# A change to a kernel

A Trainium2 kernel in raw Bass. Each change is traced through the code before it is run; then its result is given, and at the end why.

## The inputs

From the reference program:

~~~python
D_MODEL = 2048
BATCH = 1
SEQ = 512
DEPTH = 1
DEC_BATCH = 8
DEC_SEQ = 4
PAST_LEN = 1024
PAGE_SIZE = 128
N_META = 16
HEAD_DIM = 64
ATTN_WIDTH = D_MODEL // 2
N_HEADS = ATTN_WIDTH // HEAD_DIM
N_KV_HEADS = 2
GROUP = N_HEADS // N_KV_HEADS
KV_WIDTH = N_KV_HEADS * HEAD_DIM
WINDOW = 128
BLOCK = WINDOW
CONV_CH = D_MODEL - ATTN_WIDTH
CONV_WIDTH = 31
MIX_WIDTH = ATTN_WIDTH + CONV_CH
IN_COLS = ATTN_WIDTH + 2 * KV_WIDTH + 2 * CONV_CH
D_FF = 5504
FFN_CONV_WIDTH = 3
LN_EPS = 1e-5
ALPHA = (2 * DEPTH) ** 0.25
BETA = (8 * DEPTH) ** -0.25
kernel_name = 'hymba_conformer_swa_sink_convffn_step'
_drawn_inputs = setup_inputs
def setup_inputs(seed: int = 0) -> dict:
    key = jax.random.key(seed)
    ks = jax.random.split(key, 24)
    def nrm(k, shape, scale):
        return jax.random.normal(k, shape, jnp.float32) * scale
    return {
        'x_prompt': nrm(ks[0], (BATCH, SEQ, D_MODEL), 1.0),
        'x_sample': nrm(ks[1], (DEC_BATCH, DEC_SEQ, D_MODEL), 1.0),
        'state_attn_k': nrm(ks[2], (DEPTH, DEC_BATCH, WINDOW, N_KV_HEADS, HEAD_DIM), 1.0),
        'state_attn_v': nrm(ks[3], (DEPTH, DEC_BATCH, WINDOW, N_KV_HEADS, HEAD_DIM), 1.0),
        'state_conv': nrm(ks[4], (DEPTH, DEC_BATCH, CONV_WIDTH - 1, CONV_CH), 0.5),
        'state_ffn_conv': nrm(ks[5], (DEPTH, DEC_BATCH, FFN_CONV_WIDTH - 1, 2 * D_FF), 1.0),
        'meta_tokens': nrm(ks[6], (N_META, D_MODEL), 1.0),
        'w_in': nrm(ks[7], (DEPTH, D_MODEL, IN_COLS), D_MODEL ** -0.5),
        'b_in': nrm(ks[8], (DEPTH, IN_COLS), 0.02),
        'attn_sinks': nrm(ks[9], (DEPTH, N_HEADS), 1.0),
        'conv_w': nrm(ks[10], (DEPTH, CONV_WIDTH, CONV_CH), CONV_WIDTH ** -0.5),
        'conv_b': nrm(ks[11], (DEPTH, CONV_CH), 0.02),
        'conv_ln_g': 1.0 + nrm(ks[12], (DEPTH, CONV_CH), 0.02),
        'conv_ln_b': nrm(ks[13], (DEPTH, CONV_CH), 0.02),
        'w_out': nrm(ks[14], (DEPTH, MIX_WIDTH, D_MODEL), MIX_WIDTH ** -0.5 * BETA),
        'b_out': nrm(ks[15], (DEPTH, D_MODEL), 0.02),
        'ln1_g': 1.0 + nrm(ks[16], (DEPTH, D_MODEL), 0.02),
        'ln1_b': nrm(ks[17], (DEPTH, D_MODEL), 0.02),
        'ffn_w_up': nrm(ks[18], (DEPTH, D_MODEL, 2 * D_FF), D_MODEL ** -0.5),
        'ffn_conv_w': nrm(ks[19], (DEPTH, FFN_CONV_WIDTH, 2 * D_FF), FFN_CONV_WIDTH ** -0.5),
        'ffn_conv_b': nrm(ks[20], (DEPTH, 2 * D_FF), 0.02),
        'ffn_w_down': nrm(ks[21], (DEPTH, D_FF, D_MODEL), D_FF ** -0.5 * BETA),
        'ln2_g': 1.0 + nrm(ks[22], (DEPTH, D_MODEL), 0.02),
        'ln2_b': nrm(ks[23], (DEPTH, D_MODEL), 0.02),
    }
def setup_inputs(seed=0):
    import zlib
    import numpy as np
    out = dict(_drawn_inputs(seed))
    spreads = {}
    factors = {'b_in': 2.712,
     'attn_sinks': 8.0,
     'conv_b': 6.563,
     'conv_ln_g': 8.0,
     'conv_ln_b': 8.0,
     'b_out': 3.197,
     'ln1_g': 2.787,
     'ln1_b': 2.713,
     'ffn_conv_b': 6.999,
     'ln2_g': 2.828,
     'ln2_b': 2.878}
    for name, (base, spread) in spreads.items():
        noise = np.random.default_rng([zlib.crc32(name.encode()), seed]).standard_normal(out[name].shape)
        drawn = base * np.exp(spread * noise) if base else spread * noise
        out[name] = __import__('jax').numpy.asarray(drawn.astype(out[name].dtype))
    for name, factor in factors.items():
        out[name] = (out[name] * factor).astype(out[name].dtype)
    return out
~~~

## The kernel

This version passes the check below. Parts that the changes do not touch are left out, as marked.

~~~python
from contextlib import ExitStack, contextmanager
import numpy as np
import concourse.bass as bass
from concourse import mybir
F32 = mybir.dt.float32
F32R = mybir.dt.float32r
BF16 = mybir.dt.bfloat16
ALU = mybir.AluOpType
ACT = mybir.ActivationFunctionType
AX = mybir.AxisListType
P = 128
D_MODEL = 2048
SEQ, N_META = 512, 16
DEC_B, DEC_T = 8, 4
N_PROMPT = SEQ + N_META
N_SAMPLE = DEC_B * DEC_T
TOK = N_PROMPT + N_SAMPLE
# ... lines 18 to 20 left out
D0 = N_META
# ... lines 22 to 27 left out
W_TOK, D_TOK = TOK - W0, TOK - D0
LN_CUT = (W_CUT, W_CUT, D_CUT)
KT = D_MODEL // P
# ... lines 31 to 36 left out
TAPS = 31
D_FF = 5504
FT = D_FF // P
# ... lines 40 to 49 left out
OUT_A = OUT0 + KT
UP0 = OUT_A + 2 * KT
N_PROD = 7
N_UP = N_PROD * FT
SLOTS = 3
HT = W_TOK // 2
# ... lines 56 to 62 left out
RAWS = 3
EARLY_ACTS = 6
BANK_OF = (4, 5, 6, 5, 4, 5, 6)
POS = (0, 2, 3, 4, 1, 5, 6)
N_OUT = 2 * KT
# ... lines 68 to 73 stand in the diff
PARAM_AT, _at = {}, 0
for _name, _size in PARAM_SIZES.items():
    PARAM_AT[_name] = _at
    _at += _size
# ... lines 78 to 92 left out
POOLED = KT - 2
# ... lines 94 to 96 left out
class Steps:
    def __init__(self, eng, sem):
        self.eng, self.sem, self.base, self.n = eng, sem, 0, 0
    def did(self, ins):
        ins.then_inc(self.sem, 1)
        self.n += 1
    def wait(self, back=0):
        self.eng.wait_ge(self.sem, self.base + self.n - back)
# ... lines 105 to 111 left out
        self.base, self.n = start + count * per, 0
def build(nc, dram):
    ctx = ExitStack()
    with ctx:
        base = (nc.sbuf_base + 63) // 64 * 64
        big = KT * TOK * 4
        def at(name, shape, dtype, offset):
            assert offset % 32 == 0 and offset + int(np.prod(shape[1:])) * 4 // (2 if dtype == BF16 else 1) \
                <= nc.sbuf_usable_end - base, name
            return nc.alloc_sbuf_tensor_at(name, shape, dtype, offset=base + offset)
        class Region:
            def __init__(self, start, end):
                self.at, self.end = start, end
            def __call__(self, name, shape, dtype=F32):
                size = int(np.prod(shape[1:])) * (2 if dtype == BF16 else 4)
                t = at(name, shape, dtype, self.at)
                self.at += (size + 31) // 32 * 32
# ... lines 129 to 138 stand in the diff
        attn_lo = at("attn_lo", [P, QT, TOK], F32R, r2 + big)
        conv_lo = at("conv_lo", [P, CT, TOK], F32R, r2 + big + big // 2)
        c_pre = at("c_pre", [P, CT, TOK], F32, r2 + big + big // 2)
        x_raw = at("x_raw", [P, KT, TOK], F32, r2 + big)
        early = Region(r2 + big // 2, r2 + big)
        small_hist = at("small_hist", [P, 4, P], F32, early.at)
        small_new = at("small_new", [P, 4, P], F32, early.at + 4 * P * 4)
# ... lines 146 to 176 left out
        ln_sum = keep("ln_sum", [P, TOK])
# ... lines 178 to 183 left out
        w_lo3 = at("w_lo3", [P, 1024], F32R, r2 + big + 4096)
        xn = at("xn", [P, 2, TOK], F32, left.at)
        raw_a11 = left("raw_a11", [P, 1024])
        sum_1 = left("sum_1", [P, 1024])
        sum_3 = left("sum_3", [P, 1024])
        act_raw = left("act_raw", [P, RAWS, TOK])
        ln_mu = at("ln_mu", [P, TOK], F32, left.at - 2 * TOK * 4)
        ln_rs = at("ln_rs", [P, TOK], F32, left.at - 3 * TOK * 4)
        tb = at("tb", [P, 2, TOK], F32, left.at - TOK * 4)
        sum_2 = left("sum_2", [P, 1024])
        p_one = left("p_one", [P, HT])
        raw_of = (raw_a11, sum_1, sum_3, sum_2)
        ln = Region(4 * big, comb_end)
        ln_shift1 = ln("ln_shift1", [P, TOK])
# ... lines 198 to 204 stand in the diff
        ln_rstd2 = ln2("ln_rstd2", [P, TOK])
        sq2 = ln2("sq2", [P, 2, TOK])
        ln_shifts, ln_sqs, ln_rstds, sqs = (None, ln_shift1, ln_shift2), (ln_sq1, ln_sq1, ln_sq2), (ln_rstd1, ln_rstd1, ln_rstd2), (sq1, sq1, sq2)
        ff = Region(r1, big)
# ... lines 209 to 211 left out
        u_two = ff("u_two", [P, HT])
        u_three = ff("u_three", [P, HT])
# ... lines 214 to 234 left out
        def bank(b, c0=0, c1=HT):
            return acc[:, b // 2, b % 2, c0:c1]
# ... lines 237 to 240 left out
        def act_part(t, lo):
            s = t % ACT_SLOTS
            return acts[:, POS[s // 4], (s % 4 * 2 + lo) * D_TOK:(s % 4 * 2 + lo + 1) * D_TOK]
        first_half, second_half = slice(W0, W0 + HT), slice(W0 + HT, TOK)
        half_cols = (first_half, second_half)
# ... lines 246 to 249 left out
        def out_lo(i):
            return w_lo[:, i % 3, :] if i % 3 < 2 else w_lo3[:, :]
        def out_raw(i):
# ... lines 253 to 258 stand in the diff
            for c, (t0, t1) in enumerate(K_CUT):
                for i in range(STEPS0):
                    yield c, None, i, t0 + 2 * i, min(2, t1 - t0 - 2 * i)
                for m in range(OUTER, KT):
                    for i, nk in enumerate(PARTS[c]):
# ... lines 264 to 266 left out
        def sem(name):
            return ctx.enter_context(nc.semaphore(name))
        x_loaded = [sem(f"x_loaded{i}") for i in range(KT // X_PART)]
        w_loaded = [sem("w_loaded0"), sem("w_loaded1")]
        out_in = [sem("out_in0"), sem("out_in1"), sem("out_in2")]
        par_loaded, att_loaded, hist_loaded, fst_loaded = sem("par_loaded"), sem("att_loaded"), sem("hist_loaded"), sem("fst_loaded")
        stored = sem("stored")
        states_stored = sem("states_stored")
        consts_set = sem("consts_set")
        hi_ready, lo_ready, half_used = sem("hi_ready"), sem("lo_ready"), sem("half_used")
        x_hi_ready, x_lo_ready = sem("x_hi_ready"), sem("x_lo_ready")
        k_ready, v_ready, v_turned, v_tok_ready = sem("k_ready"), sem("v_ready"), sem("v_turned"), sem("v_tok_ready")
        q_ready, q_copied, sig_ready, glu_ready, conv_done = sem("q_ready"), sem("q_copied"), sem("sig_ready"), sem("glu_ready"), sem("conv_done")
        scores_ready, negmax_ready, exp_ready, inv_ready, probs_ready = sem("scores_ready"), sem("negmax_ready"), sem("exp_ready"), sem("inv_ready"), sem("probs_ready")
        turned, turned_out, pv_ready, attn_hi_ready, attn_ready = sem("turned"), sem("turned_out"), sem("pv_ready"), sem("attn_hi_ready"), sem("attn_ready")
        small_scores, small_masked, small_negmax, small_exp, small_turned, small_probs = sem("small_scores"), sem("small_masked"), sem("small_negmax"), sem("small_exp"), sem("small_turned"), sem("small_probs")
        conv_summed, conv_sq_added, squared, stat_mm, stat_used = sem("conv_summed"), sem("conv_sq_added"), sem("squared"), sem("stat_mm"), sem("stat_used")
        var_ready, std_ready, centred, mean_off, scaled, xn_ready, cut_hi, ln_out = sem("var_ready"), sem("std_ready"), sem("centred"), sem("mean_off"), sem("scaled"), sem("xn_ready"), sem("cut_hi"), sem("ln_out")
# ... lines 285 to 291 stand in the diff
        x1_ready, x1_spilled, comb_hi, comb_ready, t_made = sem("x1_ready"), sem("x1_spilled"), sem("comb_hi"), sem("comb_ready"), sem("t_made")
        p1_copied, u2_made, u3_made = sem("p1_copied"), sem("u2_made"), sem("u3_made")
        c11_made, c12_made, c21_made, c22_made = sem("c11_made"), sem("c12_made"), sem("c21_made"), sem("c22_made")
        hist_in, saved = [sem("hist_in0"), sem("hist_in1")], [sem("saved0"), sem("saved1")]
        tap0_done, tap1_done, taps_done = [sem("tap0_gate"), sem("tap0_up")], [sem("tap1_gate"), sem("tap1_up")], [sem("taps_gate"), sem("taps_up")]
        silu_done, prod_done, act_spilled, states_out = sem("silu_done"), sem("prod_done"), sem("act_spilled"), sem("states_out")
        act_in, act_hi_made, act_made, resid_in = [sem(f"act_in{i}") for i in range(RAWS)], sem("act_hi_made"), sem("act_made"), sem("resid_in")
        down_in = [sem(f"down_in{i}") for i in range(4)]
        resid_scaled = sem("resid_scaled")
        acc_added, y_ready = sem("acc_added"), sem("y_ready")
        dve_step, act_step, pool_step = sem("dve_step"), sem("act_step"), sem("pool_step")
# ... lines 303 to 310 left out
        def _(sp):
            def load_x(i):
                sp.dma_start(x_raw[:, X_PART * i:X_PART * (i + 1), :], dram["xT"][:, X_PART * i:X_PART * (i + 1), :]).then_inc(x_loaded[i], 16)
            def load_half(n, slot, src, cols=1024, first=False):
                if not first:
                    sp.wait_ge(lo_ready, n - 1)
                sp.dma_start(stage[:, slot, 0:cols], src).then_inc(w_loaded[slot], 16)
# ... lines 318 to 338 left out
            def load_out(i):
# ... lines 340 to 343 left out
                src = ws[OUT_A + i % KT] if i < N_OUT else dram["w_up"][i - N_OUT]
# ... lines 345 to 353 left out
            def load_s1(f):
                sp.dma_start(sum_1[:, :], quarter(f, 2)).then_inc(s1_in, 16)
            def load_s3(f):
                sp.dma_start(sum_3[:, :], quarter(f, 0)).then_inc(s3_in, 16)
# ... lines 358 to 361 left out
            def spill(f, p):
                sp.wait_ge(prod_done, f + 1)
                sp.dma_start(dram["act_spill"][bass.ds(f, 1)].rearrange("a p t -> (a p) t"), prod_f[:, p, :]).then_inc(act_spilled, 16)
            def up_loads(f, p):
                sp.wait_ge(s2_made, f + 1)
                sp.wait_ge(up_lo, nth(f, 0))
                load_a11(f + 1)
                sp.wait_ge(up_lo, nth(f, 2))
                load_s1(f + 1)
                sp.wait_ge(up_lo, nth(f, 3))
                load_s3(f + 1)
                sp.wait_ge(up_lo, nth(f, 4))
# ... lines 374 to 377 left out
                sp.wait_ge(up_lo, nth(f, 5))
                load_a22(f + 1)
            load_a11(0)
            load_s1(0)
            for i in range(N_OUT - 4, N_PASS):
                load_out(i)
# ... lines 384 to 393 stand in the diff
            with sp.Fori(0, (FT - 4) // 3) as i:
                for b in range(3):
                    up_loads(i * 3 + (1 + b), b)
            for f in range(FT - 3, FT - 1):
                up_loads(f, (f - 1) % 3)
            def load_down(d, cols):
                sp.dma_start(raw_of[d % 4][:, 0:cols], dram["w_down"][d, :, 0:cols]).then_inc(down_in[d % 4], 16)
            last = N_PROD * (FT - 1)
            sp.wait_ge(s2_made, FT)
            sp.wait_ge(up_lo, last + 1)
            load_down(0, 1024)
            sp.wait_ge(up_lo, last + 3)
            load_down(1, 1024)
            sp.wait_ge(up_lo, last + 4)
            load_down(2, 1024)
            spill(FT - 2, (FT - 2) % 3)
            sp.wait_ge(up_lo, last + 7)
            load_down(3, 1024)
            for d, (c, m, i, t, nk) in enumerate(down_steps()):
                if d == 4:
                    spill(FT - 1, (FT - 1) % 3)
                    for a in range(2):
                        sp.wait_ge(saved[a], FT)
                    sp.dma_start(dram["o_sf"], f_state[:, :, :, :]).then_inc(states_out, 16)
                    sp.dma_start(dram["o_pf"], f_last[:, :, :, :]).then_inc(states_out, 16)
                if d == 8:
                    sp.wait_ge(act_spilled, 16 * FT)
                    sp.wait_ge(states_out, 32)
                    sp.dma_start(resid[:, :, D0:], dram["x1_spill"]).then_inc(resid_in, 16)
                if d >= 4:
                    sp.wait_ge(up_lo, N_UP + d - 3)
                    load_down(d, nk * P * (OUTER if m is None else 1))
            for k in range(0, KT, 2):
                sp.wait_ge(y_ready, k + 2)
                sp.dma_start(dram["yT"][:, k:k + 2, :], resid[:, k:k + 2, D0:]).then_inc(stored, 16)
            sp.wait_ge(stored, 16 * (6 + KT // 2))
        @block.tensor
        def _(pe):
            def half(n, slot, a, rhs_hi, rhs_lo, cut, k0=0, nk=8, first=True, last=True, ready=None):
                pe.wait_ge(lo_ready, n + 1)
                for k in range(nk):
# ... lines 435 to 438 left out
                    for q, (wt, x) in enumerate(terms):
# ... lines 440 to 590 left out
            def out_conv(i):
# ... lines 592 to 594 left out
                else:
                    pe.wait_ge(row_added, i - 3)
                pe.wait_ge(lo_ready, OUT_A + i + 1)
                for k in range(8):
                    if i == N_OUT - 1 and k == 4:
                        row_stats_begin()
                    w = slice(k * P, (k + 1) * P)
                    for q, (wt, x) in enumerate(((out_hi(i), conv_hi), (out_hi(i), conv_lo), (out_lo(i), conv_hi))):
                        mm = pe.matmul(bank(4 + m % 4), wt[:, w], x[:, k, half_cols[h]], start=k == 0 and q == 0, stop=k == 7 and q == 2)
                mm.then_inc(half_used, 1)
# ... lines 605 to 613 stand in the diff
                mean = row_term(2, resid[:, m, second_half], False, m == KT - 1)
                if m == KT - 1:
                    mean.then_inc(row_stat, 1)
                pe.wait_ge(row_squared, KT + m + 1)
                return row_term(3, sq1[:, m % 2, second_half], False, m == KT - 1)
# ... lines 619 to 623 left out
            stat(3, 0, ln_sum, W_CUT).then_inc(stat_mm, 1)
# ... lines 625 to 629 left out
            stat(3, 2, resid[:, 0, :], W_CUT).then_inc(shift_mm, 1)
            pe.wait_ge(attn_out, 2)
            out_attn(3)
            pe.wait_ge(var_ready, 1)
# ... lines 634 to 637 left out
                pe.wait_ge(attn_out, m - 3)
                out_attn(m)
            pe.wait_ge(ln_out, CT)
# ... lines 641 to 649 stand in the diff
                    mm = pe.matmul(acc[:, a, h, 0:c1 - c0], ones[:, 1, :], src[:, c0:c1], start=start, stop=stop)
                return mm
            def ln_stat_tile(which, i):
                pe.wait_ge(*tile_ready(which, POOLED + i))
                a = stat_term(0, resid[:, POOLED + i, :], LN_CUT[which], False, i == 1)
                if i == 1:
                    a.then_inc(stat_mm, 1)
                pe.wait_ge(squared, LN_BASE[which] + POOLED + i + 1)
                return stat_term(1, sqs[which][:, i, :], LN_CUT[which], False, i == 1)
            def ln_stats_begin(which):
                def f(k):
                    if k == 4:
                        pe.wait_ge(sum_added, 2 * POOLED)
# ... lines 663 to 673 left out
            def early_product(i, j):
                pe.wait_ge(up_lo, ORDER0[j])
                for k in range(8):
                    mm = up_row(out_hi(i), out_lo(i), j, k, j == 0 and k == 0, k == 7)
                mm.then_inc(up_used, 1)
            def up_product(f, j, n):
                pe.wait_ge(up_lo, nth(f, j))
                for k in range(8):
                    mm = up_row(whi(n), wlo(n), j, k, j < 3 and k == 0, k == 7)
                mm.then_inc(up_used, 1)
# ... lines 684 to 701 left out
            pe.wait_ge(row_added, 2 * KT)
            pe.wait_ge(comb_ready, KT)
            early_product(N_OUT, 0)
            pe.wait_ge(p1_copied, 1)
# ... lines 706 to 717 stand in the diff
                    up_block(i * 3 + (1 + b), N_PROD * (1 + b))
            for f in range(FT - 3, FT):
                up_block(f, N_PROD * f)
            def down_row(n, w, a, t, start, stop):
                hi, lo = act_part(t, 0), act_part(t, 1)
                for q, (wt, x) in enumerate(((whi(n), hi), (whi(n), lo), (wlo(n), hi))):
# ... lines 724 to 735 left out
            for d, (c, m, i, t, nk) in enumerate(down_steps()):
                n, (t0, t1) = N_UP + d, K_CUT[c]
                pe.wait_ge(up_lo, n + 1)
# ... lines 739 to 758 left out
        def _(act):
# ... lines 760 to 885 left out
            act.activation(small_new[0:N_SAMPLE, :, :].rearrange("p a b -> p (a b)"), acc[0:N_SAMPLE, 0, 1, :],
                           ACT.Copy).then_inc(small_turned, 1)
            act.activation(small_meta[0:N_META, :, :].rearrange("p a b -> p (a b)"), acc[0:N_META, 1, 0, 0:2 * P],
                           ACT.Copy).then_inc(small_turned, 1)
# ... lines 890 to 892 left out
            act.activation(attn_hi[:, :, N_PROMPT:TOK].rearrange("p j (s t) -> p s j t", s=DEC_B),
                           acc[:, 1, 1, 0:2 * P].rearrange("p (s j t) -> p s j t", s=DEC_B, j=QT), ACT.Copy).then_inc(attn_hi_ready, 1)
            act.activation(attn_hi[:, :, 0:N_META], acc[:, 1, 1, 2 * P:3 * P].rearrange("p (j t) -> p j t", j=QT),
                           ACT.Copy).then_inc(attn_hi_ready, 1)
            attn_part(j, QT + 1)
            def std(which):
                act.wait_ge(var_ready, LN_NTH[which] + 1)
                act.activation(ln_rstds[which][:, toks(which)], ln_rstds[which][:, toks(which)], ACT.Sqrt).then_inc(std_ready, 1)
            def mean_out(which, a, count):
                act.wait_ge(stat_mm, count)
                act.activation(halves(ln_mu[:, toks(which)]), AL(a, which), ACT.Copy).then_inc(stat_used, 1)
            def ln_tile(which, k, func, gain, bias, split):
# ... lines 905 to 910 left out
                act.activation(split[:, k, toks(which)], xn[:, i, toks(which)], ACT.Copy).then_inc(cut_hi, 1)
            def prep_out(i):
                act.wait_ge(out_in[i % 3], i // 3 * 16 + 16)
                act.wait_ge(half_used, OUT_A + i - (1 if i < 2 else 2))
                act.activation(out_hi(i), out_raw(i), ACT.Copy).then_inc(hi_ready if i < N_OUT else up_hi, 1)
            def row_square(i):
# ... lines 917 to 923 stand in the diff
                act.activation(ln_mu[:, half_cols[h]], bank(2 * h), ACT.Copy).then_inc(row_mu, 1)
            def row_dev(h):
                act.wait_ge(row_var, h + 1)
                act.activation(ln_rstd1[:, half_cols[h]], ln_rstd1[:, half_cols[h]], ACT.Sqrt).then_inc(row_std, 1)
            def x1_tile(h, k):
                r = resid[:, k, half_cols[h]]
                act.activation(r, r, ACT.Identity, scale=pcol("ln1_g", k), bias=pcol("ln1_b", k)).then_inc(x1_ready, 1)
            def comb_top(j, k, src):
                act.activation(prod_comb(j, k, 0), src, ACT.Copy).then_inc(comb_hi, 1)
            def first_rows(k):
                for t in range(2):
                    act.wait_ge(row_scaled, 2 * k + t + 1)
                    x1_tile(0, k + 8 * t)
                act.wait_ge(x1_ready, 2 * k + 2)
# ... lines 938 to 967 left out
            def square(which, ct, s):
# ... lines 969 to 973 left out
            def up_hi_of(n, src):
                act.activation(whi(n), src[:, :], ACT.Copy).then_inc(up_hi, 1)
            def slot_free(f, j):
                act.wait_ge(up_used, f * N_PROD + (j - 2))
# ... lines 978 to 983 left out
            def hi_s1(f, n):
                act.wait_ge(s1_summed, f * 16 + 16)
                up_hi_of(n, sum_1)
            def hi_s3(f, n):
                act.wait_ge(s3_summed, f * 16 + 16)
                up_hi_of(n, sum_3)
# ... lines 990 to 995 left out
            def hi_s4(f, n):
                act.wait_ge(s4_made, f + 1)
                up_hi_of(n, sum_2)
            row_mean(1)
            row_dev(1)
            act.wait_ge(half_used, UP0)
# ... lines 1002 to 1029 stand in the diff
                    act.wait_ge(prod_done, f)
                act.activation(tbuf[:, a, :], hbuf[:, a, 0:H_OUT], ACT.Identity, scale=pcol("ffn_w", f * 6 + 3 * a),
                               bias=pcol("ffn_b", f * 2 + a)).then_inc(tap0_done[a], 1)
            def tap0_up(f):
# ... lines 1034 to 1043 left out
            def up_first(f, n):
# ... lines 1045 to 1047 left out
                act.wait_ge(up_used, f * N_PROD + 1)
                act.activation(p_one[:, :], bank(4), ACT.Copy).then_inc(p1_copied, 1)
# ... lines 1050 to 1058 left out
                act.wait_ge(up_used, f * N_PROD + 5)
                act.wait_ge(taps_done[0], f)
                act.activation(hbuf[:, 0, 0:H_FIRST], bank(4, U0 - W0), ACT.Copy).then_inc(c11_made, 1)
            def up_next(f, n):
                hi_a11(f + 1, n + 7)
# ... lines 1064 to 1070 stand in the diff
            act.wait_ge(up_used, ORDER0[3])
            hi_s4(0, 6)
            up_next(0, 0)
            with act.Fori(0, (FT - 4) // 3) as i:
                for b in range(3):
                    up_first(i * 3 + (1 + b), N_PROD * (1 + b))
                    up_next(i * 3 + (1 + b), N_PROD * (1 + b))
            for f in range(FT - 3, FT - 1):
                up_first(f, N_PROD * f)
                up_next(f, N_PROD * f)
            def down_hi(d, cols):
                n = N_UP + d
                act.wait_ge(up_used, n - 2)
                act.wait_ge(down_in[d % 4], d // 4 * 16 + 16)
                act.activation(whi(n)[:, 0:cols], raw_of[d % 4][:, 0:cols], ACT.Copy).then_inc(up_hi, 1)
            def act_top(t, freed):
                act.wait_ge(act_in[t % RAWS], t // RAWS * 16 + 16)
                act.wait_ge(up_used, freed)
                act.activation(act_part(t, 0), act_raw[:, t % RAWS, 0:D_TOK], ACT.Copy).then_inc(act_hi_made, 1)
# ... lines 1090 to 1094 left out
            act.wait_ge(up_used, last + 1)
            act.activation(p_one[:, :], bank(4), ACT.Copy).then_inc(p1_copied, 1)
# ... lines 1097 to 1149 left out
        def _(dve):
# ... lines 1151 to 1169 left out
            def taps(j, k0, k1):
                for k in range(k0, k1):
                    out, src, w = tap_acc[:, k % 2, :], glu[:, k + W0:k + N_PROMPT], pcol("conv_w", j * TAPS + k)
# ... lines 1173 to 1332 left out
            def residual(ct):
# ... lines 1334 to 1345 left out
                st.wait()
                dve.wait_ge(half_used, OUT0 + ct + 1)
                dve.scalar_tensor_tensor(out=halves(r), in0=AW(a), scalar=pcol("b_out", ct), in1=halves(x), op0=ALU.add,
                                         op1=ALU.add).then_inc(attn_out, 1)
            def row_shift(ct):
                r = resid[:, ct, W0:]
                dve.wait_ge(attn_out, ct + 1)
                dve.tensor_tensor(r, r, ln_shift1[:, W0:], ALU.subtract).then_inc(row_shifted, 1)
            def shift(which, ct, ready):
                dve.wait_ge(*ready)
                r = tile(resid, ct, toks(which).start)
                dve.tensor_tensor(r, r, ln_shifts[which][:, toks(which)], ALU.subtract).then_inc(centred, 1)
            def prep_out(i):
# ... lines 1359 to 1362 left out
                dve.tensor_tensor(out_lo(i), out_raw(i), out_hi(i).bitcast(F32), ALU.subtract).then_inc(lo_ready if i < N_OUT else up_lo, 1)
            def row_add(i):
                m, r = i % KT, resid[:, i % KT, half_cols[i // KT]]
# ... lines 1366 to 1369 left out
                    dve.wait_ge(attn_out, m + 1)
                dve.tensor_tensor(r, r, bank(4 + m % 4), ALU.add).then_inc(row_added, 1)
            def row_variance(h):
# ... lines 1373 to 1392 stand in the diff
                dve.tensor_tensor(prod_comb(j, k, 1), src, prod_comb(j, k, 0).bitcast(F32), ALU.subtract).then_inc(comb_ready, 1)
            def first_low(k):
                comb_low(0, k, resid[:, k, first_half], 2 * k + 1)
                comb_low(4, k, resid[:, k + 8, first_half], 2 * k + 2)
# ... lines 1397 to 1427 left out
            def up_lo_of(n, src):
                dve.tensor_tensor(wlo(n), src[:, :], whi(n).bitcast(F32), ALU.subtract).then_inc(up_lo, 1)
            def low(f, j, n, src):
                dve.wait_ge(up_hi, nth(f, j))
                up_lo_of(n + j, src)
            def make_s2(f):
                dve.wait_ge(s1_summed, f * 16 + 16)
                dve.wait_ge(a11_in, f * 16 + 16)
                if not (isinstance(f, int) and f == 0):
                    dve.wait_ge(up_lo, f * N_PROD)
                dve.tensor_tensor(sum_2[:, :], sum_1[:, :], raw_a11[:, :], ALU.add).then_inc(s2_made, 1)
            def make_s4(f):
                dve.wait_ge(a12_in, f * 16 + 16)
                dve.wait_ge(up_lo, nth(f, 1))
                dve.tensor_tensor(sum_2[:, :], sum_2[:, :], raw_a12[:, :], ALU.add).then_inc(s4_made, 1)
            dve.wait_ge(row_added, 2 * KT)
# ... lines 1444 to 1472 stand in the diff
                return hbuf[:, a, H_FIRST:H_PROMPT], seqs(hbuf[:, a, H_PROMPT:H_COLS])[:, :, 2:H_SEQ]
            def c12(f):
                dve.wait_ge(up_used, f * N_PROD + 7)
# ... lines 1476 to 1480 left out
                dve.tensor_tensor(prompt, bank(6, 0, H_MID), u_two[:, 0:H_MID], ALU.add)
                dve.tensor_tensor(sample, seqs(bank(6, H_MID)), seqs(u_two[:, H_MID:]), ALU.add).then_inc(c12_made, 1)
            def c22(f):
# ... lines 1484 to 1489 left out
                dve.scalar_tensor_tensor(out=sample, in0=seqs(bank(6, H_MID)), scalar=-1.0, in1=seqs(u_three[:, H_MID:]), op0=ALU.mult,
                                         op1=ALU.subtract).then_inc(c22_made, 1)
            def c21(f):
                dve.wait_ge(up_used, f * N_PROD + 6)
                dve.scalar_tensor_tensor(out=hbuf[:, 1, 0:H_FIRST], in0=bank(5, U0 - W0), scalar=-1.0, in1=p_one[:, U0 - W0:], op0=ALU.mult,
                                         op1=ALU.subtract).then_inc(c21_made, 1)
            def u2(f):
                dve.wait_ge(up_used, nth(f, 1))
                dve.wait_ge(p1_copied, f + 1)
                dve.tensor_tensor(u_two[:, :], bank(5), p_one[:, :], ALU.add).then_inc(u2_made, 1)
            def u3(f):
                dve.wait_ge(up_used, nth(f, 3))
                dve.tensor_tensor(u_three[:, :], bank(5), p_one[:, :], ALU.add).then_inc(u3_made, 1)
# ... lines 1503 to 1626 left out
        def _(pool):
# ... lines 1628 to 1688 left out
            conv_sums(CT - 1, square=False)
# ... lines 1690 to 1694 left out
            def sums(which, ct, s):
# ... lines 1696 to 1698 left out
                pool.tensor_tensor(ln_sum[:, t], ln_sum[:, t], resid[:, bass.ds(ct, 1), t].rearrange("p a t -> p (a t)"),
                                   ALU.add).then_inc(sum_added, 1)
                pool.wait_ge(squared, ct + (LN_BASE[which] + 1))
# ... lines 1702 to 1744 stand in the diff
                pool.wait_ge(s1_in, f * 16 + 16)
                pool.dma_start(sum_1[:, :], quarter(f, 3), accum_op=ALU.add).then_inc(s1_summed, 16)
            def sum_s3(f):
                pool.wait_ge(s3_in, f * 16 + 16)
                pool.dma_start(sum_3[:, :], quarter(f, 2), accum_op=ALU.add).then_inc(s3_summed, 16)
            def seq(a):
                return hbuf[:, a, H_PROMPT:H_COLS].rearrange("p (s t) -> p s t", s=DEC_B)
            def kept(f, a):
                return f_state[:, bass.ds(f, 1), a, :].rearrange("p a (s t) -> p (a s) t", t=2)
# ... lines 1754 to 1772 left out
            def load_act(t):
                pool.wait_ge(act_spilled, 16 * t + 16)
                if t >= RAWS:
# ... lines 1776 to 1782 stand in the diff
            with pool.Fori(1, FT - 1) as f:
                up_block(f)
            f = FT - 1
# ... lines 1786 to 1793 left out
            load_act(RAWS + 2)
            save(f, 0, c12_made)
            for t in range(2 * RAWS, FT):
# ... lines 1797 to 1804 stand in the diff
                for s in range(2):
                    sums(2, i * 2 + s, s)
            pool.wait_ge(stat_used, 2)
# ... lines 1808 to 1891 left out
def kernel(**inputs):
# ... lines 1893 to 1896 left out
    dram = {n: nc.dram_tensor(n, a.shape, mybir.dt.from_np(a.dtype), kind="ExternalInput").ap() for n, a in arrays.items()}
    for n, shape in _OUTS.items():
        dram[n] = nc.dram_tensor(n, shape, F32, kind="ExternalOutput").ap()
    dram["x1_spill"] = nc.dram_tensor("x1_spill", (P, KT, D_TOK), F32, kind="Internal").ap()
    dram["act_spill"] = nc.dram_tensor("act_spill", (FT, P, D_TOK), F32, kind="Internal").ap()
# ... lines 1902 to 1915 left out
~~~

## The check

Each version is built for the chip and then run in the instruction-level simulator with its race detector on. The run must end, and the outputs must be finite and agree with the reference within bounds. A version can fail by a data race, a semaphore race, a deadlock, NaN or inf, wrong values, a read of memory that it has not written, or a refusal by the build. The simulator fills memory that was never written with NaN and refuses most reads of bytes that still belong to an earlier tile.

## Change 1, to the kernel above

~~~diff
--- before.py
+++ after.py
@@ -68,6 +68,8 @@
 N_PASS = N_OUT + 2
 ORDER0 = (1, 3, 4, 5, 2, 6, 7)
 ROWS_AT = (0, 1, 3, 4, 5, 7, 8, 10)
+GROUPS = 4
+ALL_COMB = KT + 5 * GROUPS
 PARAM_SIZES = dict(b_k=1, b_v=1, b_q=QT, b_g=CT, b_a=CT, conv_b=CT, cln_g=CT, cln_b=CT, b_out=KT,
                    ln1_g=KT, ln1_b=KT, ln2_g=KT, ln2_b=KT, ffn_b=2 * FT, ffn_w=2 * FT * FTAPS,
                    conv_w=CT * TAPS, sinks=QT * N_KV, sinks_small=6)
@@ -129,10 +131,12 @@
                 assert self.at <= self.end, (name, self.at, self.end)
                 return t
         r1, r2 = 0, 2 * big
+        flat = at("flat", [P, (nc.sbuf_usable_end - base) // 4], F32, 0)
         x_hi = at("x_hi", [P, KT, TOK], F32R, r1)
         x_lo = at("x_lo", [P, KT, TOK], F32R, r1 + big)
         resid = at("resid", [P, KT, TOK], F32, r1)
         comb = at("comb", [P, N_PROD, 8, 2, HT], F32R, r1 + big)
+        comb_sum = [at(f"comb_sum{j}", [P, 8, 2, HT], F32, r1 + big + POS[j] * 64 * HT) for j in range(N_PROD)]
         acts = at("acts", [P, N_PROD, 16 * HT], F32R, r1 + big)
         attn_hi = at("attn_hi", [P, QT, TOK], F32R, r2)
         conv_hi = at("conv_hi", [P, CT, TOK], F32R, r2 + big // 2)
@@ -198,7 +202,7 @@
         ln.at = 4 * big + 3328
         ln_sq1 = ln("ln_sq1", [P, 2, TOK])
         ln_rstd1 = ln("ln_rstd1", [P, TOK])
-        sq1 = ln("sq1", [P, 2, TOK])
+        sq1 = at("sq1", [P, 2, TOK], F32, r2)
         ln2 = Region(big + POS[4] * 64 * HT, big + (POS[4] + 1) * 64 * HT)
         ln_shift2 = ln2("ln_shift2", [P, TOK])
         ln_sq2 = ln2("ln_sq2", [P, 2, TOK])
@@ -253,6 +257,18 @@
             return stage[:, i % 3, :] if i % 3 < 2 else sum_3[:, :]
         def nth(f, j):
             return f * N_PROD + j + 1 if not (isinstance(f, int) and f == 0) else ORDER0[j]
+        def row_and_square(m, h):
+            square_at = r2 // 4 + (m % 2) * TOK
+            return bass.AP(tensor=flat, offset=m * TOK + half_cols[h].start,
+                           ap=[[(nc.sbuf_usable_end - base) // 4, P], [square_at - m * TOK, 2], [1, HT]])
+        def group_rows(g, t, h):
+            return resid[:, 2 * g + 8 * t:2 * g + 8 * t + 2, half_cols[h]]
+        def group_comb(j, g, b):
+            return comb[:, POS[j], 2 * g:2 * g + 2, b, :]
+        def group_sum(j, g):
+            return comb_sum[j][:, 2 * g:2 * g + 2, 1, :]
+        def twice(b):
+            return bank(b).unsqueeze(1).broadcast_to([P, 2, HT])
         def prod_comb(j, k, b):
             return comb[:, POS[j], k, b, :]
         def down_steps():
@@ -285,7 +301,7 @@
         shift_mm, shift_ready, sum_added = sem("shift_mm"), sem("shift_ready"), sem("sum_added")
         attn_out, row_shifted, row_added, row_squared, row_summed = sem("attn_out"), sem("row_shifted"), sem("row_added"), sem("row_squared"), sem("row_summed")
         row_stat, row_mu, row_var, row_std, row_rstd = sem("row_stat"), sem("row_mu"), sem("row_var"), sem("row_std"), sem("row_rstd")
-        row_off, row_scaled, row_off2, row_scaled2 = sem("row_off"), sem("row_scaled"), sem("row_off2"), sem("row_scaled2")
+        row_off, row_scaled = sem("row_off"), sem("row_scaled")
         a11_in, s1_in, s3_in, a12_in, a22_in = sem("a11_in"), sem("s1_in"), sem("s3_in"), sem("a12_in"), sem("a22_in")
         s1_summed, s3_summed, s2_made, s4_made = sem("s1_summed"), sem("s3_summed"), sem("s2_made"), sem("s4_made")
         up_hi, up_lo, up_used = sem("up_hi"), sem("up_lo"), sem("up_used")
@@ -384,10 +400,10 @@
             sp.wait_ge(up_lo, 1)
             load_s3(0)
             for k in range(8):
-                sp.wait_ge(x1_ready, KT + 2 * k + 2)
+                sp.wait_ge(x1_ready, KT + 4 * (k // 2) + 4)
                 sp.dma_start(dram["x1_spill"][:, k::8, :], resid[:, k::8, D0:]).then_inc(x1_spilled, 16)
             sp.wait_ge(x1_spilled, 128)
-            sp.wait_ge(comb_ready, 7 * 8)
+            sp.wait_ge(comb_ready, ALL_COMB)
             load_a12(0)
             load_a22(0)
             up_loads(0, None)
@@ -605,9 +621,9 @@
             def row_term(b, src, start, stop):
                 return pe.matmul(bank(b), ones[:, 1, :], src, start=start, stop=stop)
             def row_stats_begin():
-                pe.wait_ge(row_summed, 2 * (KT + POOLED))
-                row_term(2, ln_sum[:, second_half], True, False)
-                row_term(3, ln_sq1[:, 0, second_half], True, False)
+                pe.wait_ge(row_summed, KT + POOLED)
+                row_term(2, ln_sq1[:, 0, second_half], True, False)
+                row_term(3, ln_sq1[:, 1, second_half], True, False)
                 row_last(POOLED)
             def row_last(m):
                 pe.wait_ge(row_added, KT + m + 1)
@@ -641,9 +657,9 @@
             for i in range(N_OUT):
                 out_conv(i)
                 if i == KT + 1:
-                    pe.wait_ge(row_summed, 2 * KT)
-                    row_term(0, ln_sum[:, first_half], True, True).then_inc(row_stat, 1)
-                    row_term(1, ln_sq1[:, 0, first_half], True, True).then_inc(row_stat, 1)
+                    pe.wait_ge(row_summed, KT)
+                    row_term(0, ln_sq1[:, 0, first_half], True, True).then_inc(row_stat, 1)
+                    row_term(1, ln_sq1[:, 1, first_half], True, True).then_inc(row_stat, 1)
             row_last(KT - 1).then_inc(row_stat, 1)
             def stat_term(a, src, cut, start, stop):
                 for h, (c0, c1) in enumerate(cut):
@@ -706,12 +722,12 @@
             early_product(N_OUT + 1, 4)
             pe.wait_ge(up_lo, 4)
             for k in range(8):
-                pe.wait_ge(comb_ready, KT + 5 * k + 4)
+                pe.wait_ge(comb_ready, KT + 5 * (k // 2) + 4)
                 for j in (1, 2):
                     mm = up_row(whi(j), wlo(j), j, k, k == 0, k == 7)
                     if k == 7:
                         mm.then_inc(up_used, 1)
-            pe.wait_ge(comb_ready, 7 * 8)
+            pe.wait_ge(comb_ready, ALL_COMB)
             up_rest(0, 0, first=True)
             with pe.Fori(0, (FT - 4) // 3) as i:
                 for b in range(3):
@@ -917,7 +933,7 @@
                 m, t = i % KT, half_cols[i // KT]
                 act.wait_ge(row_added, i + 1)
                 if i >= 2:
-                    act.wait_ge(row_summed, 2 * i - 2)
+                    act.wait_ge(row_summed, i - 1)
                 act.activation(sq1[:, m % 2, t], resid[:, m, t], ACT.Square).then_inc(row_squared, 1)
             def row_mean(h):
                 act.wait_ge(row_stat, 2 * h + 1)
@@ -1002,28 +1018,31 @@
             act.wait_ge(up_used, 1)
             act.activation(p_one[:, :], bank(4), ACT.Copy).then_inc(p1_copied, 1)
             hi_s2(0, 1)
-            def second_rows(k):
+            def second_rows(g):
+                act.wait_ge(row_scaled, KT + 2 * g + 2)
                 for t in range(2):
-                    act.wait_ge(row_scaled2, 2 * k + t + 1)
-                    x1_tile(1, k + 8 * t)
+                    for k in (2 * g, 2 * g + 1):
+                        x1_tile(1, k + 8 * t)
+            def group_top(j, g, src):
+                act.activation(group_comb(j, g, 0), src, ACT.Copy).then_inc(comb_hi, 1)
+            def group_tops(g):
+                act.wait_ge(x1_ready, KT + 4 * g + 4)
+                group_top(6, g, group_rows(g, 1, 1))
+                for n, j in enumerate((2, 3, 1, 5)):
+                    act.wait_ge(t_made, 4 * g + n + 1)
+                    group_top(j, g, group_sum(j, g))
             second_rows(0)
-            for k in range(8):
-                act.wait_ge(x1_ready, KT + 2 * k + 2)
-                comb_top(6, k, resid[:, k + 8, second_half])
-                act.wait_ge(t_made, 4 * k + 3)
-                comb_top(2, k, bank(7))
-                comb_top(1, k, bank(0))
-                comb_top(3, k, bank(1))
-                if k == 0:
-                    act.wait_ge(up_lo, 2)
-                    hi_s1(0, 2)
-                if k == 4:
-                    act.wait_ge(up_used, 2)
-                    hi_s3(0, 3)
-                if k < 7:
-                    second_rows(k + 1)
-                act.wait_ge(t_made, 4 * k + 4)
-                comb_top(5, k, bank(7))
+            second_rows(1)
+            act.wait_ge(up_lo, 2)
+            hi_s1(0, 2)
+            group_tops(0)
+            second_rows(2)
+            group_tops(1)
+            second_rows(3)
+            act.wait_ge(up_used, 2)
+            hi_s3(0, 3)
+            group_tops(2)
+            group_tops(3)
             def tap0(f, a):
                 act.wait_ge(hist_in[a], f + 1)
                 if not (isinstance(f, int) and f == 0):
@@ -1064,7 +1083,7 @@
                 slot_free(f, 8)
                 hi_s2(f + 1, n + 8)
             act.wait_ge(x1_spilled, 128)
-            act.wait_ge(comb_ready, 7 * 8)
+            act.wait_ge(comb_ready, ALL_COMB)
             act.wait_ge(up_used, ORDER0[2])
             hi_a22(0, 5)
             act.activation(hbuf[:, 0, 0:H_FIRST], bank(4, U0 - W0), ACT.Copy).then_inc(c11_made, 1)
@@ -1373,20 +1392,22 @@
                 t = half_cols[h]
                 dve.wait_ge(row_stat, 2 * h + 2)
                 dve.wait_ge(row_mu, h + 1)
-                st.did(dve.tensor_tensor(ln_sq1[:, 1, t], bank(2 * h), ln_mu[:, t], ALU.mult))
+                st.did(dve.tensor_tensor(ln_sum[:, t], bank(2 * h), ln_mu[:, t], ALU.mult))
                 st.wait()
-                st.did(dve.tensor_tensor(ln_rstd1[:, t], bank(2 * h + 1), ln_sq1[:, 1, t], ALU.subtract))
+                st.did(dve.tensor_tensor(ln_rstd1[:, t], bank(2 * h + 1), ln_sum[:, t], ALU.subtract))
                 st.wait()
                 dve.tensor_scalar(ln_rstd1[:, t], ln_rstd1[:, t], 0.0, LN_EPS, ALU.max, ALU.add).then_inc(row_var, 1)
             def row_inverse(h):
                 t = half_cols[h]
                 dve.wait_ge(row_std, h + 1)
-                dve.reciprocal(ln_rs[:, t] if h else bank(1), ln_rstd1[:, t]).then_inc(row_rstd, 1)
+                dve.reciprocal(bank(2 * h + 1), ln_rstd1[:, t]).then_inc(row_rstd, 1)
             def first_scale(k):
                 dve.wait_ge(row_rstd, 1)
-                for t in range(2):
+                rows = [resid[:, k + 8 * t, first_half] for t in range(2)]
+                for r in rows:
+                    dve.tensor_tensor(r, r, bank(0), ALU.subtract).then_inc(row_off, 1)
+                for t, r in enumerate(rows):
                     dve.wait_ge(row_off, 2 * k + t + 1)
-                    r = resid[:, k + 8 * t, first_half]
                     dve.tensor_tensor(r, r, bank(1), ALU.mult).then_inc(row_scaled, 1)
             def comb_low(j, k, src, count):
                 dve.wait_ge(comb_hi, count)
@@ -1444,29 +1465,46 @@
             make_s2(0)
             row_variance(1)
             row_inverse(1)
-            for k in range(8):
-                b11, b12 = resid[:, k, first_half], resid[:, k, second_half]
-                b21, b22 = resid[:, k + 8, first_half], resid[:, k + 8, second_half]
-                dve.wait_ge(x1_ready, KT + 2 * k + 2)
-                dve.wait_ge(comb_ready, KT + 5 * k)
-                dve.tensor_tensor(bank(7), b11, b12, ALU.subtract).then_inc(t_made, 1)
-                dve.tensor_tensor(bank(1), b22, b12, ALU.subtract).then_inc(t_made, 1)
-                dve.wait_ge(t_made, 4 * k + 1)
-                dve.scalar_tensor_tensor(out=bank(0), in0=bank(7), scalar=-1.0, in1=b22, op0=ALU.mult, op1=ALU.subtract).then_inc(t_made, 1)
-                comb_low(6, k, b22, KT + 5 * k + 1)
-                comb_low(2, k, bank(7), KT + 5 * k + 2)
-                comb_low(3, k, bank(1), KT + 5 * k + 4)
-                dve.wait_ge(t_made, 4 * k + 3)
-                dve.wait_ge(comb_ready, KT + 5 * k + 2)
-                dve.scalar_tensor_tensor(out=bank(7), in0=bank(0), scalar=-1.0, in1=b21, op0=ALU.mult, op1=ALU.subtract).then_inc(t_made, 1)
-                comb_low(1, k, bank(0), KT + 5 * k + 3)
-                if k == 0:
-                    low(0, 1, 0, sum_2)
-                if k == 1:
-                    low(0, 2, 0, sum_1)
-                if k == 5:
-                    low(0, 3, 0, sum_3)
-                comb_low(5, k, bank(7), KT + 5 * k + 5)
+            def norm(g):
+                dve.wait_ge(row_rstd, 2)
+                for t in range(2):
+                    r = group_rows(g, t, 1)
+                    dve.tensor_tensor(r, r, twice(2), ALU.subtract).then_inc(row_off, 1)
+                for t in range(2):
+                    r = group_rows(g, t, 1)
+                    dve.wait_ge(row_off, KT + 2 * g + t + 1)
+                    dve.tensor_tensor(r, r, twice(3), ALU.mult).then_inc(row_scaled, 1)
+            def sums_of(g):
+                b11, b12, b21, b22 = group_rows(g, 0, 0), group_rows(g, 0, 1), group_rows(g, 1, 0), group_rows(g, 1, 1)
+                t_of = {j: group_sum(j, g) for j in (1, 2, 3, 5)}
+                dve.wait_ge(x1_ready, KT + 4 * g + 4)
+                dve.tensor_tensor(t_of[2], b11, b12, ALU.subtract).then_inc(t_made, 1)
+                dve.tensor_tensor(t_of[3], b22, b12, ALU.subtract).then_inc(t_made, 1)
+                dve.wait_ge(t_made, 4 * g + 1)
+                dve.scalar_tensor_tensor(out=t_of[1], in0=t_of[2], scalar=-1.0, in1=b22, op0=ALU.mult, op1=ALU.subtract).then_inc(t_made, 1)
+                dve.wait_ge(t_made, 4 * g + 3)
+                dve.scalar_tensor_tensor(out=t_of[5], in0=t_of[1], scalar=-1.0, in1=b21, op0=ALU.mult, op1=ALU.subtract).then_inc(t_made, 1)
+            def lows_of(g):
+                dve.wait_ge(t_made, 4 * g + 4)
+                for n, j in enumerate((6, 2, 3, 1, 5)):
+                    src = group_rows(g, 1, 1) if j == 6 else group_sum(j, g)
+                    dve.wait_ge(comb_hi, KT + 5 * g + n + 1)
+                    dve.tensor_tensor(group_comb(j, g, 1), src, group_comb(j, g, 0).bitcast(F32), ALU.subtract).then_inc(comb_ready, 1)
+            norm(0)
+            norm(1)
+            low(0, 1, 0, sum_2)
+            sums_of(0)
+            norm(2)
+            sums_of(1)
+            lows_of(0)
+            low(0, 2, 0, sum_1)
+            norm(3)
+            sums_of(2)
+            lows_of(1)
+            sums_of(3)
+            lows_of(2)
+            low(0, 3, 0, sum_3)
+            lows_of(3)
             def seqs(ap):
                 return ap.rearrange("p (s t) -> p s t", s=DEC_B)
             def second(a):
@@ -1702,43 +1740,23 @@
                 q = ln_sqs[which][:, 0, t]
                 pool.tensor_tensor(q, q, sqs[which][:, s, t], ALU.add).then_inc(sum_added, 1)
             def row_sums(i):
-                m, t = i % KT, half_cols[i // KT]
-                pool.wait_ge(row_added, i + 1)
+                m, h = i % KT, i // KT
+                pool.wait_ge(row_squared, i + 1)
                 if i:
-                    pool.wait_ge(row_summed, 2 * i)
-                pool.tensor_tensor(ln_sum[:, t], ln_sum[:, t], resid[:, m, t], ALU.add).then_inc(row_summed, 1)
-                pool.wait_ge(row_squared, i + 1)
-                q = ln_sq1[:, 0, t]
-                pool.tensor_tensor(q, q, sq1[:, m % 2, t], ALU.add).then_inc(row_summed, 1)
-            def clear(which):
-                st.did(pool.memset(ln_sum[:, :], 0.0))
-                st.did(pool.memset(ln_sqs[which][:, 0, :], 0.0))
-                st.wait()
+                    pool.wait_ge(row_summed, i)
+                total = ln_sq1[:, :, half_cols[h]]
+                pool.tensor_tensor(total, total, row_and_square(m, h), ALU.add).then_inc(row_summed, 1)
             pool.wait_ge(stat_mm, 2)
-            clear(1)
+            pool.wait_ge(var_ready, 1)
+            st.did(pool.memset(ln_sq1[:, :, :], 0.0))
+            st.wait()
             for i in range(KT + POOLED):
                 row_sums(i)
-                if KT + 2 <= i < KT + 10:
-                    k = i - (KT + 2)
-                    pool.wait_ge(row_mu, 1)
-                    for t in range(2):
-                        r = resid[:, k + 8 * t, first_half]
-                        pool.tensor_tensor(r, r, ln_mu[:, first_half], ALU.subtract).then_inc(row_off, 1)
-                if i == KT + 12:
+                if i == KT + 10:
                     pool.wait_ge(s1_in, 16)
                     pool.dma_start(sum_1[:, :], dram["w_up"][3], accum_op=ALU.add).then_inc(s1_summed, 16)
-            pool.wait_ge(row_mu, 2)
-            for k in range(8):
-                rows = [resid[:, k + 8 * t, second_half] for t in range(2)]
-                for r in rows:
-                    pool.tensor_tensor(r, r, ln_mu[:, second_half], ALU.subtract).then_inc(row_off2, 1)
-                pool.wait_ge(row_rstd, 2)
-                for t, r in enumerate(rows):
-                    pool.wait_ge(row_off2, 2 * k + t + 1)
-                    pool.tensor_tensor(r, r, ln_rs[:, second_half], ALU.mult).then_inc(row_scaled2, 1)
-                if k == 1:
-                    pool.wait_ge(s3_in, 16)
-                    pool.dma_start(sum_3[:, :], dram["w_up"][2], accum_op=ALU.add).then_inc(s3_summed, 16)
+            pool.wait_ge(s3_in, 16)
+            pool.dma_start(sum_3[:, :], dram["w_up"][2], accum_op=ALU.add).then_inc(s3_summed, 16)
             def quarter(f, q):
                 return dram["w_up"][bass.ds(f * 4 + q, 1)].rearrange("a p c -> (a p) c")
             def sum_s1(f):
@@ -1776,7 +1794,7 @@
                     pool.wait_ge(act_made, t - RAWS + 1)
                 pool.dma_start(act_raw[:, t % RAWS, 0:D_TOK], dram["act_spill"][t]).then_inc(act_in[t % RAWS], 16)
             pool.wait_ge(x1_spilled, 128)
-            pool.wait_ge(comb_ready, 7 * 8)
+            pool.wait_ge(comb_ready, ALL_COMB)
             pool.dma_start(f_state[:, :, :, :], dram["ffn_hist"]).then_inc(fst_loaded, 16)
             pool.wait_ge(fst_loaded, 16)
             up_block(0, first=True)
@@ -1797,8 +1815,9 @@
                 load_act(t)
             pool.wait_ge(act_made, FT)
             pool.wait_ge(up_used, N_UP + PER_K)
-            pool.wait_ge(row_stat, 4)
-            clear(2)
+            st.did(pool.memset(ln_sum[:, :], 0.0))
+            st.did(pool.memset(ln_sq2[:, 0, :], 0.0))
+            st.wait()
             for ct in range(SHIFT_LATE):
                 sums(2, ct, ct % 2)
             with pool.Fori(2, POOLED // 2) as i:
~~~

### Trace

1. Hunks in order.
- Constants: `GROUPS = 4`, `ALL_COMB = 16 + 20 = 36`.
- Memory: `flat` (fp32 view of SBUF from offset 0), `comb_sum[j]` (fp32 views of the comb slots), and `sq1` moved from region `ln` to `r2`.
- Helpers: `row_and_square`, `group_rows`, `group_comb`, `group_sum`, `twice`.
- Semaphores: `row_off2` and `row_scaled2` go.
- SP: x1 spills wait per pair of k; `ALL_COMB` replaces 56.
- PE: row statistics come from `ln_sq1` slots 0 and 1, `row_summed` counts are halved, and comb waits become `KT + 5 * (k // 2) + 4`.
- ACT: `row_square` reuse count; `second_rows`/`group_tops` by group.
- DVE: variance scratch becomes `ln_sum`, rstd goes to banks 1 and 3, and DVE does the mean subtraction, the scaling and the grouped sums and lows.
- Pool: one add per row, memset of both `ln_sq1` slots after `var_ready`, normalisation removed, DMA sums moved, `clear` inlined.

2. Addresses. `big` = 16·560·4 = 35840, so `r2` = 71680. `sq1` takes 71680..76160. Comb slots start at 35840, 64·HT bytes each. HT is at most 280, so slots 0 and 1 end at or below 71680. Can `comb_low(0, ...)` or `comb_low(4, ...)` hit `sq1` while rows are still being squared? POS[0]=0 and POS[4]=1, so no, whatever HT is.

3. `sq1` over `attn_hi`. `row_square(0)` waits `row_added` 1, hence `out_conv(0)`. PE issues that after all `out_attn` calls, and the Trainium skill's page on TensorE says matmuls complete in program order. The last attention reads of `attn_hi` are therefore over. `sqs[0]` also names `sq1`; whether the convolution norm squares into it lies in left-out lines. No printed line shows such a write.

4. `sq1` against slot 2 (j=1). `sums_of(0)` writes `comb_sum[1]` rows 0 and 1 there. DVE has by then passed `row_variance(1)`, which waits `row_stat` 4; that is incremented by the last matmul, which reads `sq1`. PE had waited `row_summed` 30, so Pool's reads are ordered too. This closes.

5. `row_and_square(m, h)`. For m=0 the step is 17920; for m=1, 17920+560−560 = 17920; for m=13, 18480−7280 = 11200. All fit the signed 16-bit step described in the Trainium skill's SBUF page, and the partition comes from dim 0 with one row's step. Offset `m*TOK + start` is the resid row since r1=0; adding the step gives `sq1[m%2]` at the same start. The output `ln_sq1[:, :, half]` has shape [P,2,HT], equal to the input. Both are in SBUF, legal for Pool.

6. Row sums. Each trip waits `row_squared` i+1, which ACT increments after waiting `row_added` i+1, so the resid read is ordered as well. The self wait `row_summed` i orders the accumulator. `row_square(i)` overwrites the slot used by i−2, whose sum is `row_summed` = i−1: exactly the new wait. For i=2 it waits 1; for i=16 it waits 15; for i=30, 29; for i=31, 30. PE waits 16 for the first half and 30 for the second, then adds rows 14 and 15 itself.

7. Initialisation. `ln_sq1` slot 1 is now an accumulator and is zeroed with slot 0. Could the convolution norm still use slot 1 as scratch? Pool waits `stat_mm` 2 and `var_ready` 1, and the latter marks that variance as ready. The row variance now uses `ln_sum`; its PE reads precede the row statistics, so `row_stat` orders that overwrite. The final Pool memset of `ln_sum` follows `act_made` FT, which depends on DVE work long after `row_variance(1)`. Dropping `row_stat` 4 there opens nothing.

8. Banks. Bank 0 holds the first mean, bank 1 the mean square and then rstd; banks 2 and 3 likewise. `row_inverse` overwrites bank 1 or 3 after `row_std`, which follows `row_var`, so the variance read is finished. ACT copied bank 0 or 2 before `row_mu`, which DVE waited for. PE writes banks 4 to 7 in `out_conv` and 4 to 6 in the products, so no PE access meets DVE in banks 0 to 3. `twice` gives [P,2,HT] with a step of 0, one PSUM input beside one SBUF input, within the one-PSUM-input rule.

9. DVE hazards. The skill's VectorE page says a same-engine read after write needs a semaphore. `first_scale(k)` subtracts two rows, then waits `row_off` 2k+1 and 2k+2: k=7 ends at 16. `norm(g)` waits 16+2g+t+1; g=0 gives 17 and 18, g=3 gives 23 and 24. `row_scaled` reaches 16 and then 16+2g+2, matching `second_rows`. `norm` waits `row_rstd` 2 before reading bank 3.

10. x1 counts. `second_rows(g)` adds four, so g=0 ends at 20 and g=3 at 32. SP waits 20 for k=0,1 and 32 for k=6,7; rows k and k+8 are both in the group. This closes.

11. Sums. `t_made` order is j=2, 3, 1, 5. `t_of[1]` waits 4g+1, `t_of[5]` waits 4g+3. ACT copies j=2,3,1,5 after 4g+1..4g+4. `lows_of` waits `comb_hi` 16+5g+n+1 in the order 6,2,3,1,5, as ACT increments. Its output is the same byte range as its fp32 input, element for element, and ACT's read of it is complete. PE at k=0 waits 20 (j=6,2,3,1 ready), at k=7 waits 35; both cover j=1 and 2. The total is 36.

12. Could an early sum hit live data in slots 3 to 6? `conv_hi` and `conv_lo` are last read by `out_conv`, behind `row_stat` 4. `w_lo3` at 111616 is read by `early_product(32, 0)`; every `x1_ready` of the second half follows ACT's `up_used` 1. `ln_sq1` and `ln_rstd1` in slot 6 are dead once `row_rstd` is 2.

13. Deadlock search. DVE: norm 0, norm 1, `low(0,1)`, sums 0, norm 2, sums 1, lows 0, `low(0,2)`, norm 3, sums 2, lows 1, sums 3, lows 2, `low(0,3)`, lows 3. `low(0,1)` needs `up_hi` 3 from `hi_s2`, issued before `second_rows(0)`. ACT then needs norm 0 and 1, `up_lo` 2 and `s1_summed`, sums 0, norm 2, sums 1, norm 3: all reached without a cycle. `low(0,2)` needs `hi_s1`, issued before `group_tops(0)`. `hi_s3` needs `up_used` 2 and `s3_summed`; PE's early product needs neither. `group_tops(2)` needs sums 2, whose x1 comes from `second_rows(2)`. PE waits `up_lo` 4, made by `low(0,2)`.

14. Pool DMAs. At i=26 Pool waits `s1_in`; SP loads it after `load_out(27)`, whose printed wait lines are missing, but slot reuse concerns pass 24. The `s3_in` load follows `up_lo` 1, independent of Pool's normalisation. `make_s2` waits `s1_summed` 16. No count changes.

15. Weighing. No printed line yields a fault. The riskiest new access is `sq1` placed over `attn_hi` and slot 2, closed at its ends by `act.wait_ge(row_added, i + 1)` and `dve.wait_ge(row_stat, 2 * h + 2)`. The remaining doubt is a left-out convolution use of `sq1`. The forecast is a pass.

Verdict before the run: it passes the check (chance of passing: 77 in 100).

### Result

The version read memory that it had not written, or went out of bounds.

~~~text
RuntimeError: Attempt to read data for sbuf tensor flat_49 (id: 6) accessed memory that's potentially conflicting with
  - resid_52 (line 123, 
~~~

## Trying a fix

The message refuses a read through `flat_49`, because bytes of it conflict with `resid_52`; the rest of the list is cut. `flat` is read only by `row_and_square`, in Pool's new `pool.tensor_tensor(total, total, row_and_square(m, h), ALU.add)`. For `m=0` its first run starts at `half_cols[h].start`, inside `resid`, and its second lies 17920 elements on, inside `sq1`. Both were written through their own allocations, `resid` by DVE and `sq1` by ACT, and nothing is ever written through `flat`. Step 5 checked addresses and step 6 order, but not which allocation the bytes belong to. The line that sets it off is the hand-built pattern on `tensor=flat`. A repair that keeps the single add must write both operands through the allocation that the add reads. Making `resid` and `sq1` views of `flat` does so at unchanged addresses and keeps one add per row. `comb_sum` is written and read under its own names, so it needs no such repair.

~~~diff
--- before.py
+++ after.py
@@ -135,5 +135,5 @@
         x_hi = at("x_hi", [P, KT, TOK], F32R, r1)
         x_lo = at("x_lo", [P, KT, TOK], F32R, r1 + big)
-        resid = at("resid", [P, KT, TOK], F32, r1)
+        resid = flat[:, r1 // 4:r1 // 4 + KT * TOK].rearrange("p (k t) -> p k t", k=KT)
         comb = at("comb", [P, N_PROD, 8, 2, HT], F32R, r1 + big)
         comb_sum = [at(f"comb_sum{j}", [P, 8, 2, HT], F32, r1 + big + POS[j] * 64 * HT) for j in range(N_PROD)]
@@ -203,5 +203,5 @@
         ln_sq1 = ln("ln_sq1", [P, 2, TOK])
         ln_rstd1 = ln("ln_rstd1", [P, TOK])
-        sq1 = at("sq1", [P, 2, TOK], F32, r2)
+        sq1 = flat[:, r2 // 4:r2 // 4 + 2 * TOK].rearrange("p (k t) -> p k t", k=2)
         ln2 = Region(big + POS[4] * 64 * HT, big + (POS[4] + 1) * 64 * HT)
         ln_shift2 = ln2("ln_shift2", [P, TOK])
~~~

Every write of `resid` and `sq1` now goes through `flat`, the allocation that `row_and_square` names, so the combined read meets its own bytes. Shapes, addresses and counts stay as they were. The risks are a left-out helper that needs an allocated tensor rather than a view, and a check that takes the whole span between the two runs, which would include comb bytes. A later fault hidden by this one is also possible. A pass is more likely than not. Chance of passing: 66 in 100.

The patched version was refused by the build.

~~~text
DOES NOT COMPILE: (TensorTensor: I-13099)Source Kernel "kernel:"File "kernel.py",line 1414 [INTERNAL_ERROR] [NCC_IBIR228] State buffer allocation failed: total size of tensors that need to be allocated in state buffer to execute I-13099 exceeds state buffer per-partition capacity.
Total accessed bytes per partition: 335616
Tensor details:
flat_49: 212856 Bytes per Partition and total of: 27245568 Bytes in SB
comb_52: 122752 Bytes per Partition and total of: 15712256 Bytes in SB
comb_52: 122752 Bytes per Partition and total of: 15712256 Bytes in SB
SB partition size: 229376
[cut]
~~~

### A second try, on top of the first

The `resid` ownership message no longer shows, but whether the views cured it is not yet known: the build now refuses, so the patch fell short. NCC_IBIR228 sums the whole tensors that an instruction names: `flat_49` has 212856 bytes per partition and `comb_52` 122752, near the reported 335616 and above 229376. The reported line 1414 falls in `comb_low`, or in `first_low` that calls it; its subtract reads `resid`, now a view of `flat`, and reads and writes `comb`. `flat` was declared over all of usable SBUF, while its last needed byte is the end of `sq1`: 71680 + 2 * 560 * 4 = 76160. The repair tried here is to declare only that much and give the same row length to the hand-built pattern, whose dim 0 must step exactly one row. The sum is then 76160 + 122752 = 198912. Shrinking `flat` keeps the single add.

~~~diff
--- before.py
+++ after.py
@@ -132,5 +132,5 @@
                 return t
         r1, r2 = 0, 2 * big
-        flat = at("flat", [P, (nc.sbuf_usable_end - base) // 4], F32, 0)
+        flat = at("flat", [P, r2 // 4 + 2 * TOK], F32, 0)
         x_hi = at("x_hi", [P, KT, TOK], F32R, r1)
         x_lo = at("x_lo", [P, KT, TOK], F32R, r1 + big)
@@ -261,5 +261,5 @@
             square_at = r2 // 4 + (m % 2) * TOK
             return bass.AP(tensor=flat, offset=m * TOK + half_cols[h].start,
-                           ap=[[(nc.sbuf_usable_end - base) // 4, P], [square_at - m * TOK, 2], [1, HT]])
+                           ap=[[r2 // 4 + 2 * TOK, P], [square_at - m * TOK, 2], [1, HT]])
         def group_rows(g, t, h):
             return resid[:, 2 * g + 8 * t:2 * g + 8 * t + 2, half_cols[h]]
~~~

The sum of 198912 bytes leaves 30464 under the limit of 229376, enough for parameters and small scratch in the same instruction. The pitch and the declared row agree, and the last access ends exactly at `flat`'s end. What remains open is a left-out instruction naming `flat` beside several large tensors, the ownership check over the span between the two runs, and the possible left-out use of `sq1` that step 3 names. A pass is somewhat more likely than not. Chance of passing: 66 in 100.

The patched version passed the check.

The run confirms that reads and writes through one allocation satisfy the ownership check, over separate runs of rows too, and that the shorter `flat` fits the build's sum; it was not run on a chip. The patch moves no byte, access or wait: the program does the same, and only the naming and the declared size of `flat` that the check objected to have changed. It gives up nothing of the change. Whether a left-out line uses `sq1` stays unseen, though the check passed.

## Why change 1 failed

The deciding rule comes from the first run's message: most reads, this add's among them, must go through the allocation under which their bytes were last written. Before the change Pool met it without effort, with one add reading `resid` and another reading `sq1`, each under the name of its writer. No semaphore can supply this, because the objection is to ownership.

The second rule comes from the build: the tensors that one instruction names are counted at their whole declared size, however little of them it touches. A view therefore brings its whole parent into every instruction that uses it.

A chip should not be harmed by the failing version. The Trainium skill's SBUF page describes an operand as a start address with steps, and both forms give the same ones. `row_squared` orders the reads behind their writers.

The trace in hindsight. Step 5 went wrong. It proved that the offset and the step reach the right bytes, then stopped: "Offset `m*TOK + start` is the resid row since r1=0". Equal addresses were taken as enough. Step 1 had listed `flat` as a new view, yet no later step asked who writes under that name.

`comb_sum`, the other new alias, shows the contrast: `sums_of` writes it through `group_sum` before `group_tops` and `lows_of` read it through the same name.

Step 15's "No printed line yields a fault" was false, since the `flat` read stands in the printed diff. It ranked `sq1` over `attn_hi` as riskiest, but the untested owner of the `flat` read was the greater risk. The steps of 17920 and 11200, the `row_summed` waits and the `comb_ready` total of 36 hold, and the patched version keeps them all.

Two reasons were too broad, though neither opens a fault. Step 8 leaves out that `row_term` makes PE write banks 0 to 3, banks 2 and 3 even inside the last `out_conv`; the `row_stat` waits order DVE behind those writes. Step 11's equal byte range does not apply to j=6, whose input is `group_rows(g, 1, 1)`.

To carry over. When a change reads existing bytes through a new overlapping SBUF tensor, check that the last write of those bytes before each read was made under that same name; for most reads, matching addresses and complete semaphores alone do not satisfy this simulator. Views sliced from one shared allocation, as in the patched version, do. The build counts the whole allocation in each instruction that names it, so the tensors that one instruction names must together fit in a partition at their declared sizes.
